# A change to a kernel

A Trainium2 kernel in raw Bass. Each change is traced through the code before it is run; then its result is given, and at the end why.

## The inputs

From the reference program:

~~~python
D_MODEL = 1024
BATCH = 1
SEQ = 256
DEPTH = 1
POOL_WINDOWS = (2, 4, 8, 16)
POOL_WIDTH = D_MODEL // 2
POOL_GROUP = POOL_WIDTH // len(POOL_WINDOWS)
HEAD_DIM = 64
N_HEADS = (D_MODEL // 2) // HEAD_DIM
N_KV_HEADS = 2
ATTN_WIDTH = N_HEADS * HEAD_DIM
KV_WIDTH = N_KV_HEADS * HEAD_DIM
WINDOW = 128
BLOCK = 128
ROPE_THETA = 500000.0
ROT_DIM = HEAD_DIM // 4
MIX_WIDTH = POOL_WIDTH + ATTN_WIDTH
IN_WIDTH = POOL_WIDTH + ATTN_WIDTH + 2 * KV_WIDTH
D_FF = 2816
EPS = 1e-6
NEG_INF = -1e30
CHUNK = 64
Q_BLOCK = 128
N_MEM = 256
SSD_HEADS = 16
SSD_HEAD_DIM = 64
SSD_D_INNER = SSD_HEADS * SSD_HEAD_DIM
SSD_GROUPS = 4
SSD_STATE = 128
SSD_CONV = 4
SSD_XBC = SSD_D_INNER + 2 * SSD_GROUPS * SSD_STATE
MLA_HEADS = 16
MLA_Q_RANK = 384
MLA_KV_RANK = 256
MLA_NOPE = 64
MLA_ROPE = 32
MLA_V = 64
ROPE_THETA_2 = 10000.0
MIX_WIDTH_2 = SSD_D_INNER + MLA_HEADS * MLA_V
IN_SSD = SSD_D_INNER + SSD_XBC + SSD_HEADS
IN_MLA = MLA_Q_RANK + MLA_KV_RANK + MLA_ROPE
MEM_HEADS = 4
def setup_inputs(seed=0):
    out = dict(first_inputs(seed))
    for name, value in second_inputs(seed + 1).items():
        if name != "x":
            out[name + "_2"] = value
    return out
def setup_inputs(seed=0):
    import zlib
    import numpy as np
    out = dict(_drawn_inputs(seed))
    spreads = {}
    factors = {'sinks': 5.391,
     'ffn2_post': 3.181,
     'norm_mix_w_2': 4.384,
     'ssd_conv_b_2': 8.0,
     'ssd_norm_w_2': 6.729,
     'mla_q_norm_w_2': 8.0,
     'mla_kv_norm_w_2': 8.0,
     'norm_memx_w_2': 8.0,
     'norm_mem_w_2': 8.0,
     'norm_ffn_w_2': 6.183,
     'ffn_conv_b_2': 26.319,
     'norm_final_w_2': 22.069,
     'ssd_d_2': 24.293}
    for name, (base, spread) in spreads.items():
        noise = np.random.default_rng([zlib.crc32(name.encode()), seed]).standard_normal(out[name].shape)
        drawn = base * np.exp(spread * noise) if base else spread * noise
        out[name] = __import__('jax').numpy.asarray(drawn.astype(out[name].dtype))
    for name, factor in factors.items():
        out[name] = (out[name] * factor).astype(out[name].dtype)
    return out
~~~

## The kernel

This version passes the check below. Parts that the changes do not touch are left out, as marked.

~~~python
from contextlib import ExitStack
import numpy as np
import concourse.bass as bass
from concourse import mybir
F32 = mybir.dt.float32
F32R = mybir.dt.float32r
BF16 = mybir.dt.bfloat16
I32 = mybir.dt.int32
ACT = mybir.ActivationFunctionType
ALU = mybir.AluOpType
AX = mybir.AxisListType
P = 128
TT = 2
S = TT * P
D = 1024
KT = D // P
DFF = 2816
EPS = 1e-6
# ... lines 19 to 21 left out
HEADS, HD = 8, 64
# ... lines 23 to 26 left out
QK = NOPE + ROPE
# ... lines 28 to 32 left out
MEMH, MEMD = 4, 256
FC = 256
NCH = DFF // FC
RING = 3
UW = 2048
# ... lines 38 to 51 left out
NORMS = [("f0", (1024,)), ("win", (1024,)), ("wa", (512,)), ("wp", (512,)), ("f1", (1024,)), ("in2", (1024,)),
         ("mla", (QR, KVR)), ("out_ssd", (256,) * 4), ("out_mla", None), ("mk", (1024,)),
         ("mq", (1024,)), ("mo", None), ("f2", (1024,))]
NIDX = {n: i for i, (n, _) in enumerate(NORMS)}
BY_TILE = ("f0", "win", "wa", "f1", "in2", "f2")
X_TILES = ("f0", "win", "f1", "in2", "f2")
TILE_ENDS = ("f0", "wout", "f1", "mo", "f2")
SCALE_FIRST = ("wa", "wp", "out_ssd", "mk", "mq")
SLOT0 = {"wp": 4}
GROUPS = [("mla", g, (1, 2), 4, MV) for g in range(4)] + [("mem", g, (2, 2), 2, MEMD) for g in range(2)]
WINDOWS = [(0, (0, 1, 2, 3)), (0, (4, 5, 6, 7)), (1, (0, 1)), (1, (2, 3)), (1, (4, 5)), (1, (6, 7))]
PT_BY_ACT = (0, 1, 3, 5)
WOUT_ROWS = (4, 6, 0, 2)
ROWS, _at = {}, {0: 0, 1: 0, 2: 0, 3: 0}
for _name, _tile, _k in [("mix_pre", 0, 8), ("ffn2_pre", 0, 8), ("norm_mix_w_2", 0, 8),
                         ("norm_memx_w_2", 0, 8), ("norm_mem_w_2", 0, 8), ("norm_ffn_w_2", 0, 8),
                         ("mla_q_norm_w_2", 0, 3), ("mla_kv_norm_w_2", 0, 2), ("g_pool", 0, 4),
                         ("g_attn", 0, 4), ("ssd_norm_w_2", 0, 8),
                         ("ssd_conv_w_2", 1, 64), ("ssd_conv_b_2", 1, 16)]:
# ... lines 71 to 80 left out
def col(name):
    if name == "ffn1_pre":
        return COL_F0
    t, r, _ = ROWS[name]
    return COL_AT[t] + r
C_ID, C_TRI, C_GT, C_BAND, C_MASK, C_FREQ = 0, 128, 256, 384, 384 + 4 * 384, 384 + 4 * 384 + 256
NFREQ = ROT1 // 2 + ROT2 // 2
C_N = C_FREQ + NFREQ
def constants():
# ... lines 90 to 104 left out
    f2 = 1.0 / (THETA2 ** (np.arange(0, ROT2, 2) / ROT2))
# ... lines 106 to 112 left out
def two_blocks(nc, a, consts, mla_rows, out):
    with ExitStack() as ctx:
        def sb(name, shape, dt=F32):
            return ctx.enter_context(nc.sbuf_tensor(name, shape, dt))
        def sem(name):
            return ctx.enter_context(nc.semaphore(name))
        raw = [sb(f"raw{i}", [P, UW]) for i in range(RING)]
        w_hi = [sb(f"w_hi{i}", [P, UW], F32R) for i in range(RING)]
        w_lo = [sb(f"w_lo{i}", [P, UW], F32R) for i in range(RING)]
        X = sb("X", [P, TT, D])
        xs = sb("xs", [P, TT, D])
        xT_hi = sb("xT_hi", [P, KT, S], F32R)
        xT_lo = sb("xT_lo", [P, KT, S], F32R)
        hT_hi = sb("hT_hi", [P, 2, S], F32R)
        hT_lo = sb("hT_lo", [P, 2, S], F32R)
        xd_end = sb("xd_end", [P, D])
        junk = xd_end
        gain_row = sb("gain_row", [P, D])
# ... lines 131 to 139 left out
        post_ssq = sb("post_ssq", [P, TT])
        half_ssq = sb("half_ssq", [P, TT, 2])
        post_rstd = sb("post_rstd", [P, TT])
# ... lines 143 to 156 left out
        p_sum = sb("p_sum", [P, 2, TT, 4])
        rec = sb("rec", [P, 2, TT, 4])
        conv_now = sb("conv_now", [P, 8, 2])
# ... lines 160 to 166 stand in the diff
        arena = sb("arena", [P, 18784])
        def view(at, *dims):
            v = arena[:, at:at + int(np.prod(dims))]
# ... lines 170 to 175 left out
        act_in = view(0, TT, 512)
        conv_y = view(1024, 4, S)
        silu_g = view(2048, 2, 256)
        act_s = view(2560, 2, 256)
# ... lines 180 to 211 left out
        PROB = {"mla": (4448, 9568, 1536), "mem": (12288, 14336, 1024)}
        def prob(gi):
            at, _, n = PROB[GROUPS[gi][0]]
            return view(at + gi % 2 * n, n)
        def prob_T(gi):
            _, at, n = PROB[GROUPS[gi][0]]
            return view(at + gi % 2 * n, n)
        ps = ctx.enter_context(nc.psum_tensor("ps", [P, 8, 512], F32))
        dn = ps[:, 4:8, :].rearrange("p (t h) n -> p t (h n)", t=TT)
# ... lines 221 to 225 left out
        ident = cst[:, C_ID:C_ID + P]
# ... lines 227 to 233 left out
        weights_in = [sem(f"weights_in{i}") for i in range(RING)]
        (rounded, resid, unit_used) = map(sem, ("rounded", "resid", "unit_used"))
        x_in = [sem(f"x_in{t}") for t in range(TT)]
        (small_in, pos_in, ident_in, rows_in, gain_in, mem_in, mask_rows_in, out_written) = map(sem, (
            "small_in", "pos_in", "ident_in", "rows_in", "gain_in", "mem_in", "mask_rows_in", "out_written"))
        (cols_ps, cols_ready, consts_bf, half_ready, exp_warm) = map(sem, (
            "cols_ps", "cols_ready", "consts_bf", "half_ready", "exp_warm"))
        (ang_ready, trig_ready) = map(sem, ("ang_ready", "trig_ready"))
        (ssq_done, rstd_done, scaled, xt_ps, xt_hi, xt_lo) = map(sem, (
            "ssq_done", "rstd_done", "scaled", "xt_ps", "xt_hi", "xt_lo"))
        (gu_ps, silu_done, s_ready, hT_ps, hT_hi_done, hT_lo_done) = map(sem, (
            "gu_ps", "silu_done", "s_ready", "hT_ps", "hT_hi_done", "hT_lo_done"))
# ... lines 246 to 251 stand in the diff
            "post_ssq_done", "post_sum_done", "post_rstd_done", "post_t", "x_half", "x_ready"))
        (z1_act, z1_dve, pool_half, dT_ps, dT_ready, pool_ps, pool_ready) = map(sem, (
            "z1_act", "z1_dve", "pool_half", "dT_ps", "dT_ready", "pool_ps", "pool_ready"))
        (rope1_done, qT1_ps, kT1_ps, qT1_ready, kT1_ready) = map(sem, (
            "rope1_done", "qT1_ps", "kT1_ps", "qT1_ready", "kT1_ready"))
        (sc1_ps, neg1_ready, p1_ready, arg1_ready, sexp1_ready, pT1_ps, pT1_act, pT1_dve, o1_ps, o1_ready) = map(sem, (
            "sc1_ps", "neg1_ready", "p1_ready", "arg1_ready", "sexp1_ready", "pT1_ps", "pT1_act", "pT1_dve", "o1_ps",
            "o1_ready"))
        (wa_factor0, wa_scaled0) = map(sem, ("wa_factor0", "wa_scaled0"))
        (sc_ps, negm_ready, p_ready, pT_ps, pT_ready, o_ps, o_ready) = map(sem, (
            "sc_ps", "negm_ready", "p_ready", "pT_ps", "pT_ready", "o_ps", "o_ready"))
        (in2_act, in2_dve, xbT_ps, conv_first, conv_tap, xbc_ready) = map(sem, (
            "in2_act", "in2_dve", "xbT_ps", "conv_first", "conv_tap", "xbc_ready"))
        (dt_arg, dt_exp, adt_ready, dt_ready, cum_ps, cum_exp, cb_ps, cbm_ready) = map(sem, (
            "dt_arg", "dt_exp", "adt_ready", "dt_ready", "cum_ps", "cum_exp", "cb_ps", "cbm_ready"))
        (off_read, side_added, y0_read, zs_ready) = map(sem, ("off_read", "side_added", "y0_read", "zs_ready"))
        (xs_ps, xs_tok_ready, xdt_ready, skip_ready, xd_end_ready, steps_ready, dm_ps, dm_exp, dm_masked, y_ps,
         off_ps, y_ready) = map(sem, ("xs_ps", "xs_tok_ready", "xdt_ready", "skip_ready", "xd_end_ready",
                                      "steps_ready", "dm_ps", "dm_exp", "dm_masked", "y_ps", "off_ps", "y_ready"))
        (q2_act, q2_dve, kv_ps, kv_act, kv_dve, k_rope_done, k_rope_spread, rope2_done, mT_ps, mT_act,
         mT_dve) = map(sem, ("q2_act", "q2_dve", "kv_ps", "kv_act", "kv_dve", "k_rope_done",
                             "k_rope_spread", "rope2_done", "mT_ps", "mT_act", "mT_dve"))
        (m_act, m_dve, m3_ps, m3_act, m3_dve) = map(sem, ("m_act", "m_dve", "m3_ps", "m3_act", "m3_dve"))
        (act_step, dve_step, pool_step) = map(sem, ("act_step", "dve_step", "pool_step"))
# ... lines 276 to 301 left out
        XU = ["f0", "wout", "f1", "out_ssd", "out_mla", "mo", "f2"]
        POST = ["f0", "wout", "f1", "final"]
        POST_SCALE = {"f0": 2.0, "wout": 1.0, "f1": 2.0, "final": 1.0}
# ... lines 305 to 309 left out
        def half_is_done(engine, name, t, h):
            if t and h:
                engine.wait_ge(unit_used, END[name])
            else:
                engine.wait_ge(half_done, 3 * TILE_ENDS.index(name) + 2 * t + h + 1)
# ... lines 315 to 332 left out
        def _(sp):
# ... lines 334 to 401 left out
            two_row_tiles("mk", a["w_mem_k_2"][0])
            two_row_tiles("mv", a["w_mem_v_2"][0])
            two_row_tiles("mq", a["w_mem_q_2"][0])
# ... lines 405 to 413 stand in the diff
            def link(ins):
                steps_n[0] += 1
                ins.then_inc(act_step, 1)
# ... lines 417 to 419 left out
            def split(k, c=0):
                if isinstance(c, int) and k + 3 * c >= UNITS:
                    return
                n = width(k) if isinstance(c, int) else UW
                act.wait_ge(weights_in[k % RING], 32 * c + 32 * (k // RING + 1))
# ... lines 425 to 434 stand in the diff
                    for i, src in enumerate(mem_parts[name]):
                        n, at = parts[i], COL0.get(name, 0) + sum(parts[:i])
                        for t in tiles:
                            if name in X_TILES:
                                if XS_OF[name]:
                                    act.wait_ge(x_ready, 2 * XS_OF[name] - 1 + t)
                                else:
                                    act.wait_ge(x_in[t], 16)
                            elif name in XS_OF:
                                act.wait_ge(x_ready, 2 * XS_OF[name])
                            dst = xs[:, t, at:at + n]
                            if name == "mk":
                                dst = junk[:, :]
                                act.wait_ge(post_ssq_done, 4 * POST.index("f1") + 4)
                                act.wait_ge(ssq_done, parts_done("out_ssd") + t)
                            act.activation(dst, src[:, t, :], ACT.Square, scale=float(n) ** -0.5,
                                           accum_out=sums_of(name)[:, t, PART0.get(name, 0) + i:PART0.get(name, 0) + i + 1])\
                                .then_inc(ssq_done, 1)
            def turned(name, first, n):
                parts = dict(NORMS)[name]
                for k in range(first, first + n):
                    act.wait_ge(xt_ps, kts(name, min(k // 2 * 2 + 2, kt_of(name))))
                    src = ps[:, TURN_BANK[name] + k // 2, k % 2 * S:k % 2 * S + S]
                    if parts:
                        g = col(GAIN[name]) + k
                        act.activation(xT_hi[:, SLOT0.get(name, 0) + k, :], src, ACT.Copy,
                                       scale=cols[:, g:g + 1]).then_inc(xt_hi, 1)
                    else:
                        act.activation(xT_hi[:, k, :], src, ACT.Copy).then_inc(xt_hi, 1)
# ... lines 464 to 471 stand in the diff
                    act.activation(xT_hi[:, k, t * P:t * P + P], turn_at(name, t, k), ACT.Copy,
                                   scale=cols[:, g:g + 1]).then_inc(xt_hi, 1)
            def norm_by_tile(name):
                for t in range(TT):
                    turned_tile(name, t)
# ... lines 477 to 499 stand in the diff
                j = c if peeled is None else 0
                fc = f * NCH + (peeled if peeled is not None else 2)
                split(k + 2, j)
                if peeled != 0 or conv:
                    split(k + 3, j)
                if peeled == NCH - 1:
                    split(k + 4)
                for t in range(TT):
                    if t == 0:
                        act.wait_ge(gu_ps, j + (fc + 1))
                    else:
                        act.wait_ge(unit_used, 3 * j + (k + 2))
                    if conv:
                        act.activation(act_in[:, t, :], ps[:, t, :], ACT.Copy, scale=rstd[:, t, 0:1]).then_inc(u_ready, 1)
                    else:
                        act.activation(silu_g[:, t, :], ps[:, t, 0:FC], ACT.Silu, scale=rstd[:, t, 0:1]).then_inc(silu_done, 1)
                if peeled == 0 and not conv:
                    split(k + 3, j)
                if peeled == NCH - 1:
# ... lines 519 to 525 stand in the diff
                    for q in range(4):
                        act.activation(conv_y[:, q, :], ps[:, 2 + q // 2, q % 2 * S:q % 2 * S + S], ACT.Identity,
                                       bias=conv_now[:, 6 + q // 2, q % 2:q % 2 + 1],
                                       scale=conv_now[:, 4 + q // 2, q % 2:q % 2 + 1]).then_inc(tap2, 1)
# ... lines 530 to 537 stand in the diff
                        act.wait_ge(end_hT_ps, TT * f + t + 1)
                        act.activation(hT_half(hT_hi, t), hT_half(ps[:, 2, :].rearrange("p (q n) -> p q n", q=2), t),
                                       ACT.Copy).then_inc(end_hT_hi, 1)
                else:
                    act.wait_ge(hT_ps, j + (hT_n(fc) + 1))
                    act.activation(hT_hi[:, :, :].rearrange("p a b -> p (a b)"), ps[:, 2, :],
                                   ACT.Copy).then_inc(hT_hi_done, 1)
            def feed_forward(f, conv):
                name = f"f{f}"
                u = U0[name]
                if f == 0:
                    act.wait_ge(cols_ps, 1)
# ... lines 550 to 557 stand in the diff
                    squares(name, (1,))
                else:
                    norm_by_tile(name)
                rstd_is(name)
                chunk(f, conv, u, 0, 0)
                chunk(f, conv, u + 2, 0, 1)
                with act.Fori(0, NCH - 3) as j:
                    chunk(f, conv, u + 5, j, None)
                if f == 0:
                    act.wait_ge(cols_ps, 2)
                    act.activation(cols[:, 0:NCOLS], ps[:, 3, 0:NCOLS], ACT.Copy).then_inc(cols_ready, 1)
# ... lines 569 to 575 left out
            def exps(gi):
                kind, g, nk, hg, dv = GROUPS[gi]
                scale = {"mla": QK ** -0.5, "mem": MEMD ** -0.5}[kind]
# ... lines 579 to 582 left out
                for t in range(TT):
                    act.wait_ge(negm_ready, 2 * gi + t + 1)
                    n = nk[t] * P
                    for h in range(hg):
                        last = act.activation(prob(gi)[:, at:at + n], banks(0, 3)[:, at:at + n], ACT.Exp,
                                              bias=neg_max[:, b, t, h:h + 1], scale=scale,
                                              accum_out=p_sum[:, b, t, h:h + 1])
# ... lines 590 to 610 left out
            def window_exps(w):
# ... lines 612 to 616 left out
                for i, h in enumerate(heads):
                    c = t * HEADS + h
                    last = act.activation(prob1[w % 2][:, i * n:i * n + n], ps[:, w % 2, i * n:i * n + n], ACT.Exp,
                                          bias=neg1[:, c:c + 1], scale=HD ** -0.5, accum_out=sum1[:, c:c + 1])
# ... lines 621 to 633 left out
            def wa_turned(t):
                act.wait_ge(xt_ps, kts("wa", 4 * t + 4))
                for k in range(4):
                    g = col("g_attn") + k
                    act.activation(xT_hi[:, k, t * P:t * P + P], wa_at(t, k), ACT.Copy,
                                   scale=cols[:, g:g + 1]).then_inc(xt_hi, 1)
# ... lines 640 to 685 left out
            for n in range(5):
# ... lines 687 to 690 left out
                if n < 4:
                    if n >= 2:
                        act.wait_ge(xbT_ps, n - 1)
                    act.activation(xbc_in[n % 2][:, 0, :], ps[:, b, :], ACT.Copy,
                                   scale=rstd[:, 0, 0:1]).then_inc(in2_act, 1)
                else:
                    act.activation(tail[:, 0, 0:512], ps[:, b, :], ACT.Copy,
                                   scale=rstd[:, 0, 0:1]).then_inc(in2_act, 1)
                if n >= 1:
# ... lines 700 to 703 left out
                    for q in range(4):
                        ft = 4 * m + q
                        act.activation(conv_x[:, q, :], ps[:, 4 + m % 2 * 2 + q // 2, q % 2 * S:q % 2 * S + S],
                                       ACT.Identity, bias=cols[:, col("ssd_conv_b_2") + ft:col("ssd_conv_b_2") + ft + 1],
                                       scale=cols[:, col("ssd_conv_w_2") + 48 + ft:col("ssd_conv_w_2") + 49 + ft])\
# ... lines 709 to 714 left out
            act.activation(tail[:, 0, 512:TAILW], ps[:, IN2_BANKS[5], 0:TAILW - 512], ACT.Copy,
                           scale=rstd[:, 0, 0:1]).then_inc(in2_act, 1)
# ... lines 717 to 725 left out
            def z_out(n):
                c, b = IN2_CHUNKS[n], IN2_BANKS[n]
                act.wait_ge(unit_used, in2_unit0(n) + 2)
                for t in range(TT):
                    last = act.activation(zg[:, t, 512 * c:512 * c + 512], ps[:, b + t, :], ACT.Copy,
                                          scale=rstd[:, t, 0:1])
# ... lines 732 to 808 left out
        def _(pool):
# ... lines 810 to 921 left out
            def taps(c, n):
                nc.gpsimd.tensor_copy(conv_now[:, :, :], fcols[:, :, bass.ds(n, 2)]).then_inc(taps_ready, 1)
# ... lines 924 to 929 left out
        def _(dve):
# ... lines 931 to 935 left out
            TTn = nc.vector.tensor_tensor
            STT = nc.vector.scalar_tensor_tensor
            def scale_rows(dst, src, factor):
                return nc.vector.tensor_scalar(dst, src, factor, None, ALU.mult)
            def split(k, c=0):
                if isinstance(c, int) and k + 3 * c >= UNITS:
                    return
                n = width(k) if isinstance(c, int) else UW
# ... lines 944 to 956 stand in the diff
                parts = dict(NORMS)[name]
                if name in SCALE_FIRST:
                    rstd_is(name)
                    at = COL0.get(name, 0)
                    for i, src in enumerate(mem_parts[name]):
                        for t in range(TT):
                            c = PART0.get(name, 0) + i
                            last = nc.vector.tensor_scalar(xs[:, t, at:at + parts[i]], src[:, t, :], rstd[:, t, c:c + 1],
# ... lines 965 to 967 left out
            def turned(name, first, n):
                parts = dict(NORMS)[name]
                for k in range(first, first + n):
# ... lines 971 to 973 left out
                    hi = xT_hi[:, slot, :].bitcast(F32)
                    if parts:
                        g = col(GAIN[name]) + k
                        STT(out=xT_lo[:, slot, :], in0=src, scalar=cols[:, g:g + 1], in1=hi, op0=ALU.mult,
                            op1=ALU.subtract).then_inc(xt_lo, 1)
                    else:
                        TTn(xT_lo[:, k, :], src, hi, ALU.subtract).then_inc(xt_lo, 1)
# ... lines 981 to 983 left out
            def turned_tile(name, t, first=0, n=KT):
                for k in range(first, first + n):
                    if k % 2 == 0:
                        dve.wait_ge(xt_hi, kts(name, t * KT + k + 2))
                    g = col(GAIN[name]) + k
                    STT(out=xT_lo[:, k, t * P:t * P + P], in0=turn_at(name, t, k), scalar=cols[:, g:g + 1],
                        in1=xT_hi[:, k, t * P:t * P + P].bitcast(F32), op0=ALU.mult, op1=ALU.subtract).then_inc(xt_lo, 1)
            def times_gain(name, t):
                i = POST.index(name)
                for h in range(2):
                    n = 4 * i + 2 * t + h + 1
                    dve.wait_ge(post_ssq_done, n)
                    if h:
                        STT(out=post_ssq[:, t:t + 1], in0=half_ssq[:, t, 0:1], scalar=EPS * POST_SCALE[name] ** 2,
                            in1=half_ssq[:, t, 1:2], op0=ALU.add, op1=ALU.add).then_inc(post_sum_done, 1)
                    c = slice(512 * h, 512 * h + 512)
                    TTn(xs[:, t, c], ps[:, 4 + 2 * t + h, :], gain_row[:, c], ALU.mult).then_inc(post_t, 1)
            def into_x(name, t):
                i = POST.index(name)
                dve.wait_ge(post_t, 4 * i + 2 * t + 2)
                dve.wait_ge(post_rstd_done, 2 * i + t + 1)
                for h in range(2):
                    c = slice(512 * h, 512 * h + 512)
                    STT(out=X[:, t, c], in0=xs[:, t, c], scalar=post_rstd[:, t:t + 1], in1=X[:, t, c], op0=ALU.mult,
                        op1=ALU.add).then_inc(x_ready if h else x_half, 1)
            def post_and_norm(name, after):
                dve.wait_ge(gain_in, 16 * (POST.index(name) + 1))
                times_gain(name, 0)
                into_x(name, 0)
                turned_tile(after, 0, 0, 4)
                times_gain(name, 1)
                turned_tile(after, 0, 4, 4)
                into_x(name, 1)
                turned_tile(after, 1)
            def add_to_x(name):
# ... lines 1019 to 1029 stand in the diff
                split(k + 2, j)
                if peeled != 0 or conv:
                    split(k + 3, j)
                if peeled == NCH - 1:
                    split(k + 4)
                if not conv:
                    for t in range(TT):
                        dve.wait_ge(silu_done, 2 * j + (2 * fc + t + 1))
                        STT(out=act_s[:, t, :], in0=ps[:, t, FC:2 * FC], scalar=rstd[:, t, 0:1], in1=silu_g[:, t, :],
                            op0=ALU.mult, op1=ALU.mult).then_inc(s_ready, 1)
                if peeled == 0 and not conv:
                    split(k + 3, j)
                if peeled == NCH - 1:
# ... lines 1043 to 1049 stand in the diff
                        for q in range(4):
                            dve.wait_ge(first_done, 4 * j + (4 * n + (q // 2 * 2 + 1 if tap == 1 else q) + 1))
                            src = ps[:, 2 + q // 2, q % 2 * S:q % 2 * S + S]
                            STT(out=conv_y[:, q, back:S], in0=src[:, 0:S - back],
                                scalar=conv_now[:, 2 * tap + q // 2, q % 2:q % 2 + 1], in1=conv_y[:, q, back:S],
                                op0=ALU.mult, op1=ALU.add).then_inc(tap1 if tap == 1 else tap0, 1)
                    dve.wait_ge(conv_silu, j + (n + 1))
                    TTn(act_s[:, :, :], silu_g[:, :, :], conv_y[:, 2:4, :], ALU.mult).then_inc(conv_s, 1)
                    dve.wait_ge(hT_hi_done, j + (hT_n(fc) + 1))
                    TTn(hT_lo[:, :, :], act_s[:, :, :], hT_hi[:, :, :].bitcast(F32), ALU.subtract).then_inc(hT_lo_done, 1)
                elif peeled == NCH - 1:
                    for t in range(TT):
                        dve.wait_ge(end_hT_hi, TT * f + t + 1)
                        TTn(hT_half(hT_lo, t), hT_half(ps[:, 2, :].rearrange("p (q n) -> p q n", q=2), t),
                            hT_half(hT_hi, t).bitcast(F32), ALU.subtract).then_inc(end_hT_lo, 1)
                else:
                    dve.wait_ge(hT_hi_done, j + (hT_n(fc) + 1))
                    TTn(hT_lo[:, :, :].rearrange("p a b -> p (a b)"), ps[:, 2, :],
                        hT_hi[:, :, :].rearrange("p a b -> p (a b)").bitcast(F32), ALU.subtract).then_inc(hT_lo_done, 1)
            n1 = ROT1 // 2
            def angles():
# ... lines 1071 to 1093 left out
                for part in (c1, c2, 2 * np.pi - c1 - c2):
                    link(STT(out=flat(ang[:, :, :, :]), in0=flat(turns[:, :, :, :]), scalar=-float(part),
                             in1=flat(ang[:, :, :, :]), op0=ALU.mult, op1=ALU.add))
                link(nc.vector.tensor_scalar(flat(ang[:, :, :, :])[:, NA:2 * NA], flat(ang[:, :, :, :])[:, NA:2 * NA],
                                             float(np.pi / 2), None, ALU.add))
                nc.vector.tensor_scalar(flat(ang[:, :, :, :]), flat(ang[:, :, :, :]), 3.1415925, -3.1415925,
                                        ALU.min, ALU.max).then_inc(ang_ready, 1)
            def feed_forward(f, conv):
                name = f"f{f}"
# ... lines 1103 to 1110 stand in the diff
                chunk(f, conv, u, 0, 0)
                chunk(f, conv, u + 2, 0, 1)
                with dve.Fori(0, NCH - 3) as j:
                    chunk(f, conv, u + 5, j, None)
# ... lines 1115 to 1121 left out
            def row_max(gi):
                kind, g, nk, hg, dv = GROUPS[gi]
                scale = {"mla": QK ** -0.5, "mem": MEMD ** -0.5}[kind]
# ... lines 1125 to 1422 left out
            nc.vector.tensor_copy(v3[:, 1, :], dn[:, 1, :]).then_inc(m_dve, 1)
# ... lines 1424 to 1428 left out
            dense("mo", 4)
            add_tile("mo", 0)
            add_tile("mo", 1)
# ... lines 1432 to 1448 stand in the diff
                (lh, ll), (rh, rl) = lhs, rhs
                pe.matmul(out_, lh, rh, start=first, stop=False, **kw)
                pe.matmul(out_, lh, rl, start=False, stop=False, **kw)
# ... lines 1452 to 1456 left out
            def norm(name, first=0, n=None):
                if name in SCALE_FIRST and first == 0:
                    pe.wait_ge(scaled, SCALE_FIRST.index(name) + 1)
                src = {"out_mla": o2, "mo": o3, "mla": tail[:, :, T_Q:T_Q + QR + KVR]}.get(name, xs if name in SCALE_FIRST else X)
                for t in range(TT):
                    if name in XS_OF and src is X:
                        if XS_OF[name]:
                            pe.wait_ge(x_ready, 2 * XS_OF[name] - (1 - t if name != "f2" else 0))
# ... lines 1465 to 1475 left out
            def turn_tile(name, t):
                for k in range(KT):
                    if k == 0 and not XS_OF[name]:
                        pe.wait_ge(x_in[t], 16)
                    elif k == 0:
                        pe.wait_ge(x_half, 2 * X_TILES.index(name) - 1 + t)
                    elif k == 4 and XS_OF[name]:
                        pe.wait_ge(x_ready, 2 * XS_OF[name] - 1 + t)
                    if name == "f0" and t == 0 and k == 4:
# ... lines 1485 to 1487 left out
                    pe.transpose(turn_at(name, t, k), X[:, t, k * P:k * P + P], ident).then_inc(xt_ps, 1)
            def first_chunk(name, k, done0=None):
                for t in range(TT):
# ... lines 1491 to 1496 stand in the diff
                            if k == 0 and half == 0 and t == 0 and r < 2:
                                pe.wait_ge(first_resid, 1)
                            elif t == 0:
                                pe.wait_ge(resid, k + half + 1)
                            pe.wait_ge(xt_lo, kts(name, t * KT + 4 * half + r + 1))
                            last = product(ps[:, t, :], xT(4 * half + r, t), wt(k + half, 512 * r, 512),
                                           half == 0 and r == 0, half == 1 and r == 3)
# ... lines 1504 to 1507 left out
            def by_rows(name, i, between=None):
                k = U0[name] + i
                pe.wait_ge(resid, k + 1)
# ... lines 1511 to 1534 left out
            def turned_result(name):
                for i in range(4):
                    k = U0[name] + i
                    pe.wait_ge(resid, k + 1)
                    for ft in range(KT):
                        if i == 0 or ft == 0:
                            xT_there(name, max(2 * i + 1, ft // 2 * 2 + 1))
                        for r in range(2):
                            hi, lo = wt(k, 1024 * r + P * ft, P)
# ... lines 1544 to 1556 left out
            def narrow(k, b, nk, at, n, stride, end=True):
                pe.wait_ge(resid, k + 1)
# ... lines 1559 to 1562 left out
            def gate_up(k, j, between=None):
                for half in range(2):
                    pe.wait_ge(resid, 3 * j + (k + half + 1))
                    for t in range(TT):
                        if between is not None and half == 0 and t == 1:
                            between()
                        for r in range(4):
                            last = product(ps[:, t, :], xT(4 * half + r, t), wt(k + half, 512 * r, 512),
                                           half == 0 and r == 0, half == 1 and r == 3)
                        if half == 1 and t == 0:
                            last.then_inc(gu_ps, 1)
                    last.then_inc(unit_used, 1)
            def down_part(k, r, t, first):
                for h in range(2):
                    last = product(dn[:, t, 512 * h:512 * h + 512],
# ... lines 1578 to 1586 stand in the diff
                pe.wait_ge(resid, 3 * j + (k + 1))
                for r in range(2):
                    for t in range(TT):
                        last = down_part(k, r, t, first)
                last.then_inc(unit_used, 1)
            def down_tile(k, t):
                pe.wait_ge(resid, k + 1)
# ... lines 1594 to 1596 left out
            def end_turn(f, t):
                pe.wait_ge(s_ready, 2 * (f * NCH + NCH - 1) + t + 1)
                if t:
                    pe.wait_ge(end_hT_lo, TT * f + 1)
# ... lines 1601 to 1606 stand in the diff
                        pe.wait_ge(u_ready, 2 * j + (2 * c + t + 1))
                        for q in range(4):
                            last = pe.transpose(ps[:, 2 + q // 2, q % 2 * S + t * P:q % 2 * S + t * P + P],
                                                act_in[:, t, q * P:q * P + P], ident)
                    last.then_inc(uT_ps, 1)
                else:
                    for t in range(TT):
                        pe.wait_ge(s_ready, 2 * j + (2 * (f * NCH + c) + t + 1))
                        for q in range(2):
                            last = pe.transpose(ps[:, 2, q * S + t * P:q * S + t * P + P],
                                                act_s[:, t, q * P:q * P + P], ident)
                    last.then_inc(hT_ps, 1)
# ... lines 1619 to 1623 left out
            def feed_forward(f, conv):
                name = f"f{f}"
                u = U0[name]
                n_hT = hT_n(f * NCH)
# ... lines 1628 to 1631 left out
                else:
                    pe.wait_ge(s_ready, 2 * f * NCH + 1)
# ... lines 1634 to 1636 left out
                with pe.Fori(0, NCH - 3) as j:
                    gate_up(u + 5, j)
                    down(u + 7, j, n_hT + 2, False)
                    turn(f, conv, j, 2)
                if f == 0:
                    small_columns()
                gate_up(u + 3 * NCH - 4, 0)
# ... lines 1644 to 1652 stand in the diff
                    end_turn(f, 0)
                    last = down_tile(k9, 1)
                    last.then_inc(unit_used, 1)
                    end_turn(f, 1)
                for t in range(TT):
                    if not conv:
                        pe.wait_ge(end_hT_lo, TT * f + t + 1)
# ... lines 1660 to 1666 stand in the diff
                if gi and GROUPS[gi - 1][0] == kind:
                    pe.wait_ge(p_ready, 2 * gi)
                at = 0
                for t in range(TT):
                    n = nk[t] * P
                    keys = slice(0, n)
# ... lines 1673 to 2041 left out
~~~

## The check

Each version is built for the chip and then run in the instruction-level simulator with its race detector on. The run must end, and the outputs must be finite and agree with the reference within bounds. A version can fail by a data race, a semaphore race, a deadlock, NaN or inf, wrong values, a read of memory that it has not written, or a refusal by the build. The simulator fills memory that was never written with NaN and refuses most reads of bytes that still belong to an earlier tile. The race detector takes semaphore waits and drains, with what follows from them, as order. Queue order serves between TensorE's matmuls and transposes, except in the row-tile case below; on another engine it does not order a compute instruction's write after an earlier compute instruction's read, whatever the distance. It also counts as data races, when nothing orders them, two engines on one PSUM bank and 32-partition quadrant, reads included; two matmuls from different row tiles of one tiling mode into one bank and quadrant; and two Pool instructions in which different Q7 cores both read or both write the same 16 partitions, the cores being counted from each operand's start partition. A wait on an engine's compute instruction covers its earlier compute instructions. Most reads of SBUF or PSUM bytes last written under another tensor's name are refused, padding included.

## Change 1, to the kernel above

~~~diff
--- before.py
+++ after.py
@@ -160,7 +160,10 @@
         k_rope = sb("k_rope", [P, TT, ROPE])
         sm = sb("sm", [P, 12, TT * SH])
         with ExitStack() as under_arena:
-            under_arena.enter_context(nc.sbuf_tensor("below_spare", [P, 10592], F32))
+            under_arena.enter_context(nc.sbuf_tensor("below_end_hT", [P, 4096], F32))
+            end_hi = under_arena.enter_context(nc.sbuf_tensor("end_hi", [P, 2, S], F32R))
+            end_lo = under_arena.enter_context(nc.sbuf_tensor("end_lo", [P, 2, S], F32R))
+            under_arena.enter_context(nc.sbuf_tensor("below_spare", [P, 10592 - 4096 - 4 * S], F32))
             for i in range(2):
                 w_hi.append(under_arena.enter_context(nc.sbuf_tensor(f"spare_hi{i}", [P, UW], F32R)))
                 w_lo.append(under_arena.enter_context(nc.sbuf_tensor(f"spare_lo{i}", [P, UW], F32R)))
@@ -246,6 +249,10 @@
         (end_hT_ps, end_hT_hi, end_hT_lo, half_done) = map(sem, (
             "end_hT_ps", "end_hT_hi", "end_hT_lo", "half_done"))
         (first_rounded, first_resid) = map(sem, ("first_rounded", "first_resid"))
+        (last_uT, last_tap2, last_tap1, last_tap0, last_silu, last_s, last_hi, last_lo, out_act, out_dve) = map(sem, (
+            "last_uT", "last_tap2", "last_tap1", "last_tap0", "last_silu", "last_s", "last_hi", "last_lo", "out_act",
+            "out_dve"))
+        gain_done = sem("gain_done")
         (u_ready, uT_ps, taps_ready, tap2, tap1, tap0, conv_silu, conv_s) = map(sem, (
             "u_ready", "uT_ps", "taps_ready", "tap2", "tap1", "tap0", "conv_silu", "conv_s"))
         (post_ssq_done, post_sum_done, post_rstd_done, post_t, x_half, x_ready) = map(sem, (
@@ -405,9 +412,11 @@
             two_row_tiles("mo", a["w_mem_o_2"][0])
             feed_forward("f2", a["w_ffn_up_2"][0], a["w_ffn_down_2"][0])
             for t in range(TT):
-                sp.wait_ge(x_ready, 2 * len(XU) + t + 1)
-                sp.dma_start(out[0].rearrange("(t p) n -> p t n", p=P)[:, t, :], xs[:, t, :]).then_inc(out_written, 16)
-            sp.wait_ge(out_written, 16 * TT)
+                for h, done in enumerate((out_act, out_dve)):
+                    c = slice(512 * h, 512 * h + 512)
+                    sp.wait_ge(done, t + 1)
+                    sp.dma_start(out[0].rearrange("(t p) n -> p t n", p=P)[:, t, c], xs[:, t, c]).then_inc(out_written, 16)
+            sp.wait_ge(out_written, 32 * TT)
         @block.scalar
         def _(act):
             steps_n = [0]
@@ -425,10 +434,10 @@
                 if HOME_BEFORE[k] is not None:
                     act.wait_ge(unit_used, 3 * c + (HOME_BEFORE[k] + 1))
                 act.activation(w_hi[HOME[k]][:, 0:n], raw[k % RING][:, 0:n], ACT.Copy).then_inc(rounded, 1)
-            def split_first():
+            def split_first(half):
+                c = slice(UW // 2 * half, UW // 2 * half + UW // 2)
                 act.wait_ge(weights_in[0], 32)
-                act.activation(w_hi[0][:, 0:UW // 2], raw[0][:, 0:UW // 2], ACT.Copy).then_inc(first_rounded, 1)
-                act.activation(w_hi[0][:, UW // 2:UW], raw[0][:, UW // 2:UW], ACT.Copy).then_inc(rounded, 1)
+                act.activation(w_hi[0][:, c], raw[0][:, c], ACT.Copy).then_inc(rounded if half else first_rounded, 1)
             def squares(name, tiles=range(TT)):
                 parts = dict(NORMS)[name]
                 if parts:
@@ -464,8 +473,8 @@
             def norm(name):
                 squares(name)
                 turned(name, 0, kt_of(name))
-            def turned_tile(name, t):
-                for k in range(KT):
+            def turned_tile(name, t, first=0, n=KT):
+                for k in range(first, first + n):
                     if k % 2 == 0:
                         act.wait_ge(xt_ps, kts(name, t * KT + k + 2))
                     g = col(GAIN[name]) + k
@@ -477,23 +486,28 @@
                     squares(name, (t,))
             def post(name):
                 i = POST.index(name)
-                src = X if name == "final" else dn
                 for t in range(TT):
-                    if name == "final":
-                        act.wait_ge(x_ready, 2 * len(XU) - 1 + t)
-                    if name != "final":
-                        for h in range(2):
+                    for h in range(2):
+                        src = ps[:, 4 + 2 * t + h, :]
+                        if name == "final":
+                            src = X[:, t, 512 * h:512 * h + 512]
+                            if h:
+                                act.wait_ge(x_ready, 2 * len(XU) - 1 + t)
+                            else:
+                                act.wait_ge(x_half, 2 * len(TILE_ENDS) - 1 + t)
+                        else:
                             half_is_done(act, name, t, h)
-                            if 4 * i + 2 * t + h:
-                                act.wait_ge(post_ssq_done, 4 * i + 2 * t + h)
-                            act.activation(junk[:, 512 * h:512 * h + 512], ps[:, 4 + 2 * t + h, :], ACT.Square,
-                                           scale=POST_SCALE[name] * float(D) ** -0.5,
-                                           accum_out=half_ssq[:, t, h:h + 1]).then_inc(post_ssq_done, 1)
-                        continue
-                    if 2 * i + t:
-                        act.wait_ge(post_ssq_done, 4 * i + t)
-                    act.activation(junk[:, :], src[:, t, :], ACT.Square, scale=POST_SCALE[name] * float(D) ** -0.5,
-                                   accum_out=half_ssq[:, t, 0:1]).then_inc(post_ssq_done, 1)
+                        if 4 * i + 2 * t + h:
+                            act.wait_ge(post_ssq_done, 4 * i + 2 * t + h)
+                        act.activation(junk[:, 512 * h:512 * h + 512], src, ACT.Square,
+                                       scale=POST_SCALE[name] * float(D) ** -0.5,
+                                       accum_out=half_ssq[:, t, h:h + 1]).then_inc(post_ssq_done, 1)
+                if name == "final":
+                    for t in range(TT):
+                        act.wait_ge(post_rstd_done, 2 * i + t + 1)
+                        act.wait_ge(gain_done, 2 * t + 1)
+                        act.activation(xs[:, t, 0:512], xs[:, t, 0:512], ACT.Copy,
+                                       scale=post_rstd[:, t:t + 1]).then_inc(out_act, 1)
             def rstd_is(name):
                 act.wait_ge(rstd_done, REAL.index(name) + 1)
             def chunk(f, conv, k, c, peeled):
@@ -519,7 +533,21 @@
                     split(k + 5)
                 elif peeled != 0:
                     split(k + 4, j)
-                if conv:
+                if conv and peeled == NCH - 1:
+                    n = fc - 2 * NCH
+                    act.wait_ge(taps_ready, n + 1)
+                    for p in range(2):
+                        act.wait_ge(last_uT, p + 1)
+                        for q in (p, p + 2):
+                            act.activation(conv_y[:, q, :], ps[:, 2 + q % 2, q // 2 * S:q // 2 * S + S], ACT.Identity,
+                                           bias=conv_now[:, 6 + q // 2, q % 2:q % 2 + 1],
+                                           scale=conv_now[:, 4 + q // 2, q % 2:q % 2 + 1]).then_inc(last_tap2, 1)
+                    for p in range(2):
+                        act.wait_ge(last_tap0, 2 * p + 2)
+                        act.activation(silu_g[:, p, :], conv_y[:, p, :], ACT.Silu).then_inc(last_silu, 1)
+                        act.wait_ge(last_s, p + 1)
+                        act.activation(end_hi[:, p, :], act_s[:, p, :], ACT.Copy).then_inc(last_hi, 1)
+                elif conv:
                     n = fc - 2 * NCH
                     act.wait_ge(uT_ps, j + (n + 1))
                     act.wait_ge(taps_ready, j + (n + 1))
@@ -530,8 +558,6 @@
                     act.wait_ge(tap0, 4 * j + (4 * n + 4))
                     act.activation(silu_g[:, :, :], conv_y[:, 0:2, :], ACT.Silu).then_inc(conv_silu, 1)
                     act.wait_ge(conv_s, j + (n + 1))
-                    if peeled == NCH - 1:
-                        act.wait_ge(unit_used, k + 3)
                     act.activation(hT_hi[:, :, :], act_s[:, :, :], ACT.Copy).then_inc(hT_hi_done, 1)
                 elif peeled == NCH - 1:
                     for t in range(TT):
@@ -550,8 +576,10 @@
                     act.activation(cols[:, COL_F0:COL_F0 + KT], ps[:, 3, 0:KT], ACT.Copy).then_inc(cols_ready, 1)
                     act.wait_ge(cols_ready, 1)
                 if f == 0:
-                    turned_tile(name, 0)
-                    split_first()
+                    turned_tile(name, 0, 0, 4)
+                    split_first(0)
+                    turned_tile(name, 0, 4, 4)
+                    split_first(1)
                     squares(name, (0,))
                     split(1)
                     turned_tile(name, 1)
@@ -944,13 +972,11 @@
                 dve.wait_ge(rounded, 3 * c + (k + 1))
                 TTn(w_lo[HOME[k]][:, 0:n], raw[k % RING][:, 0:n], w_hi[HOME[k]][:, 0:n].bitcast(F32),
                     ALU.subtract).then_inc(resid, 1)
-            def split_first():
-                dve.wait_ge(first_rounded, 1)
-                TTn(w_lo[0][:, 0:UW // 2], raw[0][:, 0:UW // 2], w_hi[0][:, 0:UW // 2].bitcast(F32),
-                    ALU.subtract).then_inc(first_resid, 1)
-                dve.wait_ge(rounded, 1)
-                TTn(w_lo[0][:, UW // 2:UW], raw[0][:, UW // 2:UW], w_hi[0][:, UW // 2:UW].bitcast(F32),
-                    ALU.subtract).then_inc(resid, 1)
+            def split_first(half):
+                c = slice(UW // 2 * half, UW // 2 * half + UW // 2)
+                dve.wait_ge(rounded if half else first_rounded, 1)
+                TTn(w_lo[0][:, c], raw[0][:, c], w_hi[0][:, c].bitcast(F32),
+                    ALU.subtract).then_inc(resid if half else first_resid, 1)
             def rstd_is(name):
                 dve.wait_ge(rstd_done, REAL.index(name) + 1)
             def scaled_input(name):
@@ -1019,11 +1045,13 @@
                 dve.wait_ge(unit_used, END[name])
                 for t in range(TT):
                     TTn(X[:, t, :], dn[:, t, :], X[:, t, :], ALU.add).then_inc(x_ready, 1)
+            def add_half(name, t, h):
+                half_is_done(dve, name, t, h)
+                c = slice(512 * h, 512 * h + 512)
+                TTn(X[:, t, c], dn[:, t, c], X[:, t, c], ALU.add).then_inc(x_ready if h else x_half, 1)
             def add_tile(name, t):
                 for h in range(2):
-                    half_is_done(dve, name, t, h)
-                    c = slice(512 * h, 512 * h + 512)
-                    TTn(X[:, t, c], dn[:, t, c], X[:, t, c], ALU.add).then_inc(x_ready if h else x_half, 1)
+                    add_half(name, t, h)
             def chunk(f, conv, k, c, peeled):
                 j = c if peeled is None else 0
                 fc = f * NCH + (peeled if peeled is not None else 2)
@@ -1043,7 +1071,33 @@
                     split(k + 5)
                 elif peeled != 0:
                     split(k + 4, j)
-                if conv:
+                if conv and peeled == NCH - 1:
+                    def last_tap(tap, p):
+                        back = 2 - tap
+                        for i, q in enumerate((p, p + 2)):
+                            if tap == 1:
+                                dve.wait_ge(last_tap2, 2 * p + i + 1)
+                            else:
+                                dve.wait_ge(last_tap1, 2 * p + i + 1)
+                            src = ps[:, 2 + q % 2, q // 2 * S:q // 2 * S + S]
+                            STT(out=conv_y[:, q, back:S], in0=src[:, 0:S - back],
+                                scalar=conv_now[:, 2 * tap + q // 2, q % 2:q % 2 + 1], in1=conv_y[:, q, back:S],
+                                op0=ALU.mult, op1=ALU.add).then_inc(last_tap1 if tap == 1 else last_tap0, 1)
+                    def last_product(p):
+                        dve.wait_ge(last_silu, p + 1)
+                        TTn(act_s[:, p, :], silu_g[:, p, :], conv_y[:, p + 2, :], ALU.mult).then_inc(last_s, 1)
+                    def last_rest(p):
+                        dve.wait_ge(last_hi, p + 1)
+                        TTn(end_lo[:, p, :], act_s[:, p, :], end_hi[:, p, :].bitcast(F32), ALU.subtract).then_inc(last_lo, 1)
+                    last_tap(1, 0)
+                    last_tap(0, 0)
+                    last_tap(1, 1)
+                    last_product(0)
+                    last_tap(0, 1)
+                    last_rest(0)
+                    last_product(1)
+                    last_rest(1)
+                elif conv:
                     n = fc - 2 * NCH
                     for tap, first_done in ((1, tap2), (0, tap1)):
                         back = 2 - tap
@@ -1103,8 +1157,10 @@
                 u = U0[name]
                 if f == 0:
                     dve.wait_ge(cols_ready, 1)
-                    turned_tile(name, 0)
-                    split_first()
+                    turned_tile(name, 0, 0, 4)
+                    split_first(0)
+                    turned_tile(name, 0, 4, 4)
+                    split_first(1)
                     split(1)
                     turned_tile(name, 1)
                 rstd_is(name)
@@ -1432,17 +1488,30 @@
             turned_tile("f2", 0)
             turned_tile("f2", 1)
             feed_forward(2, True)
+            def final_gain(t, h):
+                c = slice(512 * h, 512 * h + 512)
+                dve.wait_ge(x_half if h == 0 else x_ready, (2 * len(TILE_ENDS) if h == 0 else 2 * len(XU)) - 1 + t)
+                TTn(xs[:, t, c], X[:, t, c], gain_row[:, c], ALU.mult).then_inc(gain_done, 1)
+            def final_sum(t):
+                dve.wait_ge(post_ssq_done, 4 * POST.index("final") + 2 * t + 2)
+                STT(out=post_ssq[:, t:t + 1], in0=half_ssq[:, t, 0:1], scalar=EPS * POST_SCALE["final"] ** 2,
+                    in1=half_ssq[:, t, 1:2], op0=ALU.add, op1=ALU.add).then_inc(post_sum_done, 1)
+            def final_scale(t):
+                dve.wait_ge(post_rstd_done, 2 * POST.index("final") + t + 1)
+                dve.wait_ge(gain_done, 2 * t + 2)
+                scale_rows(xs[:, t, 512:1024], xs[:, t, 512:1024], post_rstd[:, t:t + 1]).then_inc(out_dve, 1)
+            dve.wait_ge(gain_in, 64)
             add_tile("f2", 0)
-            add_tile("f2", 1)
-            for t in range(TT):
-                dve.wait_ge(post_ssq_done, 4 * POST.index("final") + t + 1)
-                nc.vector.tensor_scalar(post_ssq[:, t:t + 1], half_ssq[:, t, 0:1], EPS * POST_SCALE["final"] ** 2, None,
-                                        ALU.add).then_inc(post_sum_done, 1)
-            dve.wait_ge(gain_in, 64)
-            for t in range(TT):
-                dve.wait_ge(post_rstd_done, 2 * POST.index("final") + t + 1)
-                STT(out=xs[:, t, :], in0=X[:, t, :], scalar=post_rstd[:, t:t + 1], in1=gain_row[:, :],
-                    op0=ALU.mult, op1=ALU.mult).then_inc(x_ready, 1)
+            final_gain(0, 0)
+            add_half("f2", 1, 0)
+            final_gain(0, 1)
+            final_sum(0)
+            add_half("f2", 1, 1)
+            final_gain(1, 0)
+            final_gain(1, 1)
+            final_sum(1)
+            final_scale(0)
+            final_scale(1)
         @block.tensor
         def _(pe):
             def product(out_, lhs, rhs, first, last, **kw):
@@ -1491,6 +1560,9 @@
                     for half in range(2):
                         if t == 0 and half == 0:
                             turn_tile(name, 0)
+                            if name == "f0":
+                                for _ in range(5):
+                                    pe.matmul(ps[:, 7, 0:P], ident, ident, start=True, stop=True)
                         if t == 0 and half == 1:
                             turn_tile(name, 1)
                         for r in range(4):
@@ -1578,9 +1650,9 @@
                                    (hT_hi[:, r, t * P:t * P + P], hT_lo[:, r, t * P:t * P + P]),
                                    wt(k, 1024 * r + 512 * h, 512), first and r == 0, False)
                 return last
-            def down_half(k, r, t, h):
+            def down_half(k, r, t, h, hi, lo):
                 return product(dn[:, t, 512 * h:512 * h + 512],
-                               (hT_hi[:, r, t * P:t * P + P], hT_lo[:, r, t * P:t * P + P]),
+                               (hi[:, r, t * P:t * P + P], lo[:, r, t * P:t * P + P]),
                                wt(k, 1024 * r + 512 * h, 512), False, r == 1)
             def down(k, j, n_hT, first):
                 pe.wait_ge(hT_lo_done, j + n_hT)
@@ -1601,6 +1673,14 @@
                 for q in range(2):
                     last = pe.transpose(ps[:, 2, q * S + t * P:q * S + t * P + P], act_s[:, t, q * P:q * P + P], ident)
                 last.then_inc(end_hT_ps, 1)
+            def last_turn():
+                pe.wait_ge(u_ready, 2 * NCH)
+                for p in range(2):
+                    for t in range(TT):
+                        for q in (p, p + 2):
+                            last = pe.transpose(ps[:, 2 + q % 2, q // 2 * S + t * P:q // 2 * S + t * P + P],
+                                                act_in[:, t, q * P:q * P + P], ident)
+                    last.then_inc(last_uT, 1)
             def turn(f, conv, j, c):
                 if conv:
                     for t in range(TT):
@@ -1644,9 +1724,9 @@
                 k9, k10 = u + 3 * NCH - 2, u + 3 * NCH - 1
                 if conv:
                     pe.wait_ge(hT_lo_done, n_hT + NCH - 1)
-                    turn(f, conv, 0, NCH - 1)
+                    last_turn()
                     down(k9, 0, n_hT + NCH - 1, False)
-                    pe.wait_ge(hT_lo_done, n_hT + NCH)
+                    pe.wait_ge(last_lo, 2)
                 else:
                     pe.wait_ge(hT_lo_done, n_hT + NCH - 1)
                     down_tile(k9, 0)
@@ -1660,7 +1740,7 @@
                     pe.wait_ge(resid, k10 + 1)
                     for h in range(2):
                         for r in range(2):
-                            last = down_half(k10, r, t, h)
+                            last = down_half(k10, r, t, h, *((end_hi, end_lo) if conv else (hT_hi, hT_lo)))
                         last.then_inc(unit_used if t and h else half_done, 1)
             def scores(gi):
                 kind, g, nk, hg, dv = GROUPS[gi]
~~~

### Trace

1. Hunks in order.
- SBUF: `below_spare` is cut into `below_end_hT` (4096 words), `end_hi`, `end_lo` (512 each, F32R) and a remainder. All lie under `arena`.
- New semaphores: `last_*`, `out_act`, `out_dve`, `gain_done`.
- SP: the output leaves in four half-row DMAs gated by `out_act`/`out_dve`, all on `out_written`.
- ACT `split_first(half)` and `turned_tile(first, n)`: same work, cut up.
- ACT `post`: "final" squares `X` by halves into `junk`, `half_ssq`, then scales `xs[:, t, 0:512]`.
- ACT `chunk`: new last conv chunk on banks `2 + q % 2`, writing `conv_y`, `silu_g`, `end_hi`. The `unit_used, k + 3` wait is removed.
- ACT and DVE `feed_forward(0)`: reordered.
- DVE: `split_first(half)`, `add_half`, the last conv chunk writing `end_lo`, and the new final section.
- PE: five matmuls into `ps[:, 7, 0:P]`; `down_half(hi, lo)`; `last_turn`; wait on `last_lo`.

2. Space and aliasing. 4096 + 512 + 512 + (10592 − 4096 − 1024 = 5472) = 10592, so the spare tensors stay in place. If the region starts where `arena` starts, `end_hi` is words 4096..4607 and `end_lo` 4608..5119. The printed FFN views end at 2560 + 512 = 3072, so nothing printed in f2 overlaps. Is either read under a foreign name? ACT writes `end_hi[:, p, :]` and DVE writes `end_lo[:, p, :]` for p = 0, 1, the whole tensors, before `pe.wait_ge(last_lo, 2)`. The earlier arena users in print there (`PROB["mla"]` at 4448) belong to attention. Their PE readers precede `last_uT` on PE, and their ACT readers precede waited ACT increments. Other views (lines 180 to 211) are left out.

3. Start reorder. ACT: `turned_tile("f0",0,0,4)` needs `xt_ps` 2 and 4; `split_first(0)` needs the DMA only. DVE: k = 0..3 wait `xt_hi`, then `first_rounded` 1, then k = 4..7 (`xt_hi` 8), then `rounded` 1. ACT issues these in the same order and waits on DVE for none. PE `turn_tile` issues all eight transposes before waiting on `first_resid`. The wait at `k == 4` (lines 1485 to 1487) is left out; ACT issues `cols_ready` before any of this. No cycle shows, and the counts are unchanged.

4. Warm-up matmuls. They write bank 7, columns 0..127, after `turn_tile("f0", 0)`, with `start=True`. The operands are fp32 SBUF and the output fp32 PSUM, which is legal. Does ACT or DVE read bank 7 at that time? `turn_at` is left out. Banks 0 and 1 take the gate/up products, bank 3 holds the small columns. Eight transposes of 128 columns make 1024 columns per tile, two banks' worth. In `post_and_norm`, `turned_tile(after, 0, 0, 4)` runs between `times_gain(name, 0)` (banks 4, 5) and `times_gain(name, 1)` (banks 6, 7). Tile 0's transposes are gated by `x_half`/`x_ready` of tile 0 only, so they are not ordered after the reads of banks 6 and 7, and tile 0 therefore cannot live there in the passing code. The warm-ups run during tile 0's reads and precede `turn_tile(name, 1)` in PE order, so tile 1's readers, gated on `xt_ps`, follow them. The later first `down` has `first and r == 0` as start and overwrites bank 7.

5. `last_turn`. It waits `u_ready` 22; the old formula gave 2·10 + 1 + 1 = 22. Bank 2 gets q = 0, 2 and bank 3 gets q = 1, 3; ACT and DVE use the same `2 + q % 2, q // 2 * S`. The earlier DVE reads of banks 2, 3 in chunk 9 are covered by `hT_lo_done, n_hT + NCH - 1`. ACT reads bank 2 after `last_uT` 1 while PE writes bank 3, which is a different bank.

6. ACT against DVE on one bank. ACT reads bank 2 for q = 0 (`last_tap2` = 1), then bank 2 again for q = 2 (`last_tap2` = 2). DVE `last_tap(1, 0)`: for i = 0, q = 0 it waits `last_tap2, 2*0 + 0 + 1 = 1` and reads `ps[:, 2, 0:255]`. For that read, ACT's q = 2 activation on `ps[:, 2, 256:512]` has not been waited for, and ACT does not wait on DVE before it. Both cover all 128 partitions.

7. Testing step 6 against the old code. There the wait for tap 1 was `q // 2 * 2 + 1 ... + 1`: q = 0, 1 wait for count 2 and q = 2, 3 for count 4, that is, for both ACT reads of the bank. The new wait, `2 * p + i + 1`, drops this rounding: counts 1, 2 for p = 0 and 3, 4 for p = 1. Could an earlier DVE wait cover it? Before `last_tap(1, 0)` DVE runs `split(k + 2)` and `split(k + 3)`, waiting on `rounded`, which ACT increments before the taps. That gives no cover. The Trainium skill, "PSUM — Partial Sum Buffer", states that a ScalarE read and a VectorE read of one bank and quadrant collide even on disjoint columns, and the check counts it. Data race on bank 2.

8. The same for p = 1. DVE q = 1 waits `last_tap2` 3 and reads bank 3 while ACT's q = 3 read (count 4) is unordered. `last_tap(0, 0)` in between waits only on `last_tap1`. A second instance of the fault, later.

9. Rest of the last chunk. `last_tap0` reaches 2 after p = 0 and 4 after p = 1, matching `2p + 2`. `last_silu`, `last_s`, `last_hi`, `last_lo` each reach 2. The cycle test: ACT silu(0) needs DVE step 2; `last_product(0)` needs silu(0); `last_rest(0)` needs ACT's copy after `last_s` 1; ACT silu(1) needs `last_tap(0, 1)`, issued before `last_rest(0)`. All progress. The removed `unit_used, k + 3` guarded `hT_hi`, which this chunk no longer writes. For the conv chunk the products lie with features on partitions, as `down_half` takes them.

10. Final section. `x_half` counts two per TILE_ENDS name, so f2 gives 9 and 10 = 2·5 − 1 + t. `x_ready` gives 13 and 14 = 2·7 − 1 + t. `post_ssq_done` runs 13..16; `final_sum` waits 14 and 16. `gain_done` order is (0,0), (0,1), (1,0), (1,1): ACT waits 1 and 3, DVE 2 and 4. `xs` writes follow earlier `squares("f2")` through `rstd_is`. The value is X·gain·rstd, as before. Pool's `post_rstd` code is left out; `post_sum_done` counts are unchanged.

11. Output. Four DMAs add 64 and SP waits only for the full `32 * TT` = 64, so no partial count is used. Each half is gated by its own writer.

12. Weighing. Space, names, counts and cycles close. The one fault found on printed lines is step 6: DVE's first `last_tap` read of bank 2 is unordered against ACT's second read of it, on every schedule, since no wait links them; bank 3 repeats it. The warm-up on bank 7 rests on unprinted `turn_at` but appears clear. The forecast is a PSUM bank conflict in the last chunk of f2.

Verdict before the run: it fails with a data race (chance of passing: 5 in 100).

### Result

The version failed with a data race.

~~~text
PsumBankConflict: PSUM bank conflict (core 0): DVE READ(ps) and the earlier Activation READ(ps) both use PSUM bank 2, partitions 0-31, and nothing orders them: the earlier instruction is Activation instruction #624 and engine DVE is only synchronized with Activation instructions through #623.
Prior Instruction I-1445 : ACT Activation out=[dt.float32@arena_set+1536:[[18784, 128], [1, 256]]] in=[dt.float32@ps_set+1280:[[4096, 128], [1, 256]], dt.float32@conv_now_set+14:[[16, 128], [1, 1]], dt.float32@conv_now_set+10:[[16, 128], [1, 1]], 0] func=ActivationFunctionType.Identity  update:S[last_tap2]++1
Current Instruction I-2800 : DVE TensorScalarPtr wait:S[last_tap2]>=1 out=[dt.float32@arena_set+1025:[[18784, 128], [1, 255]]] in=[dt.float32@ps_set+1024:[[4096, 128], [1, 255]], dt.float32@conv_now_set+4:[[16, 128], [1, 1]], dt.float32@arena_set+1025:[[18784, 128], [1, 255]]] op0=AluOpType.mult reverse0=False op1=AluOpType.add reverse1=False apply_transpose=False is_tensor_scalar_addr=False is_scalar_tensor_tensor=True is_tensor_tensor_scan=False negate_second_output=False  update:S[last_tap1]++1
~~~

## Trying a fix

Step 6 found this fault, and step 8 its repeat on bank 3. The earlier read at `ps_set+1280`, Activation #624, is ACT's q = 2 read. The DVE read at `ps_set+1024` waits only for `last_tap2` at 1, which orders it through #623, the q = 0 read. Both counts of a pair must be waited for.

~~~diff
--- before.py
+++ after.py
@@ -1077,5 +1077,5 @@
                         for i, q in enumerate((p, p + 2)):
                             if tap == 1:
-                                dve.wait_ge(last_tap2, 2 * p + i + 1)
+                                dve.wait_ge(last_tap2, 2 * p + 2)
                             else:
                                 dve.wait_ge(last_tap1, 2 * p + i + 1)
~~~

DVE now waits for count 2 before bank 2 and count 4 before bank 3, so both ACT reads of a bank come first. ACT reaches count 4 without waiting for DVE's taps, so no cycle arises; afterwards it reads neither bank. No count or space total changes. The remaining risk is a fault hidden later: `end_hi` and `end_lo` over left-out arena views, or the new final section, whose printed counts agree. Chance of passing: 88 in 100.

The patched version passed the check.

The run confirms the rounded counts, 2 for bank 2 and 4 for bank 3; the patched version was not run on a chip. The patch cures the fault. It gives up only DVE's q = 0 and q = 1 taps running beside ACT's second read of the same bank, an overlap that the bank rule forbids. The warm-up matmuls, `end_hi`, `end_lo` and the final section passed with it, but no run tested them alone.

## Why change 1 failed

The deciding rule comes from the check and from the Trainium skill, "PSUM — Partial Sum Buffer": two engines on one bank and quadrant collide, read against read, even on disjoint columns. The older conv path shares banks too and is protected by waiting on `q // 2 * 2 + 1` plus one, that is, for both ACT reads. By that page a chip would raise `PSUM_COLLISION` and could read wrong data where the reads overlap in time (not run).

The trace in hindsight. Step 6 decided it, and step 7 confirmed it against the older rounded wait. Step 2 rested on a guess (the region starting at `arena`) and on left-out views; steps 3, 4 and 10 rested on left-out lines. The patched version keeps `end_hi`, `end_lo`, the reorder, the matmuls into bank 7 and the final section, which settles those doubts for the check only. Step 8's conflict on bank 3 is not in the message, which reports only bank 2; the patched version does not have it.

To carry over. When two engines access one PSUM bank in the same 32-partition quadrant, check that each pair of their accesses is ordered one way or the other, reads and disjoint columns included. Here VectorE reads after ScalarE, so its wait count must cover both ScalarE reads of the bank, not only the read of its own columns.
